# A change to a kernel

A Trainium2 kernel in Tile. Each change is traced through the code before it is run; then its result is given, and at the end why.

## The inputs

From the reference program:

~~~python
D_MODEL = 1024
BATCH = 1
SEQ = 512
DEPTH = 2
GRID_W = 64
CTX_LEN = 256
N_EVEN = (DEPTH + 1) // 2
N_ODD = DEPTH // 2
MLA_HEADS = 8
MLA_Q_RANK = 384
MLA_KV_RANK = 256
MLA_NOPE = 64
MLA_ROPE = 32
MLA_V = 64
MLA_QK = MLA_NOPE + MLA_ROPE
GQA_HEADS = 8
GQA_KV_HEADS = 2
GQA_DIM = 64
EVEN_SPLITS = (MLA_Q_RANK, MLA_KV_RANK, MLA_ROPE, GQA_HEADS * GQA_DIM,
               GQA_KV_HEADS * GQA_DIM, GQA_KV_HEADS * GQA_DIM)
EVEN_IN = sum(EVEN_SPLITS)
EVEN_MIX = MLA_HEADS * MLA_V + GQA_HEADS * GQA_DIM
MLSTM_HEADS = 8
MLSTM_QK = 64
MLSTM_V = 128
MLSTM_CONV = 3
MLSTM_CHUNK = 64
ODD_SPLITS = (2 * MLSTM_HEADS * MLSTM_QK, MLSTM_HEADS * MLSTM_V, MLSTM_HEADS * MLSTM_V, 4 * MLSTM_HEADS)
ODD_IN = sum(ODD_SPLITS)
D_FF = 2816
FFN_CONV = 3
Q_BLOCK = 128
ROPE_THETA = 10000.0
EPS = 1e-6
CHUNK = 64
N_A_LAYERS = DEPTH // 2
N_B_LAYERS = DEPTH - N_A_LAYERS
D_RNN = D_MODEL
N_LRU_BLOCKS = 8
LRU_BLOCK = D_RNN // N_LRU_BLOCKS
CONV_WIDTH = 4
LRU_C = 8.0
N_HEADS = 8
def setup_inputs(seed=0):
    out = dict(first_inputs(seed))
    for name, value in second_inputs(seed + 1).items():
        if name != "x":
            out[name + "_2"] = value
    return out
def setup_inputs(seed=0):
    import zlib
    import numpy as np
    out = dict(_drawn_inputs(seed))
    spreads = {}
    factors = {'norm1_g': 3.262,
     'ffn_conv_b': 7.068,
     'mla_qa_g': 8.0,
     'mla_kva_g': 7.062,
     'mla_q_g': 8.0,
     'mla_k_g': 8.0,
     'gqa_q_g': 8.0,
     'gqa_k_g': 8.0,
     'ml_conv_b': 7.579,
     'ml_out_g': 2.991,
     'ffn1_norm_2': 4.966,
     'ffn2_norm_2': 5.804,
     'mix_norm_2': 3.497,
     'rec_b_a_2': 8.0,
     'rec_b_x_2': 8.0,
     'kv_norm_2': 4.44,
     'k_norm_2': 8.0,
     'q_norm_2': 8.0,
     'lambda_q1_2': 6.787,
     'lambda_q2_2': 12.041,
     'sub_norm_2': 131.707}
    for name, (base, spread) in spreads.items():
        noise = np.random.default_rng([zlib.crc32(name.encode()), seed]).standard_normal(out[name].shape)
        drawn = base * np.exp(spread * noise) if base else spread * noise
        out[name] = __import__('jax').numpy.asarray(drawn.astype(out[name].dtype))
    for name, factor in factors.items():
        out[name] = (out[name] * factor).astype(out[name].dtype)
    return out
~~~

## The kernel

This version passes the check below. Parts that the changes do not touch are left out, as marked.

~~~python
import math
from contextlib import ExitStack
import numpy as np
import concourse.bacc as _bacc
import concourse.bass as bass
import concourse.tile as tile
from concourse import mybir
from concourse.bass_utils import run_bass_kernel_spmd
from concourse.masks import make_identity
F32 = mybir.dt.float32
F32R = mybir.dt.float32r
AF = mybir.ActivationFunctionType
ALU = mybir.AluOpType
AX = mybir.AxisListType
PSUM = bass.MemoryType.PSUM
DRAM = bass.MemoryType.DRAM
P = 128
D = 1024
NK = 8
T = 512
TC = 256
TT = T + TC
# ... lines 23 to 37 left out
def colblock(w, c0, n=P):
    return w[:, c0:c0 + n].rearrange("(k p) n -> p k n", p=P)
class Stream:
# ... lines 41 to 43 left out
        self.st, self.hl = {}, {}
    def add(self, key, ap, raw=False):
        self.req.append((key, ap, raw))
# ... lines 47 to 49 left out
        t = self.pool.tile([P, 1024], F32, tag="ws", bufs=self.nst, name=f"ws{j}")
        v = t[:, :a * b].rearrange("p (a b) -> p a b", b=b)
        self.nc.sync.dma_start(v, ap)
        self.st[j] = (t, a, b)
# ... lines 54 to 74 left out
    def advance(self, i, held):
        last = min(i - held + self.nhl - (1 if held else 2), len(self.req) - 1)
# ... lines 77 to 81 left out
    def get(self, key, held=0, lazy=False):
        i = self.i
        assert self.req[i][0] == key, (self.req[i][0], key)
        self.i += 1
        if lazy:
            assert i < self.ns
        else:
            self.advance(i, held)
        return self.hl.pop(i)
class Kernel:
    def __init__(self, tc, I, es):
        self.tc, self.nc, self.I, self.es = tc, tc.nc, I, es
        nc = self.nc
        self.cp = es.enter_context(tc.tile_pool(name="cp", bufs=1))
# ... lines 96 to 102 left out
        self.dp = es.enter_context(tc.tile_pool(name="dp", bufs=1, space=DRAM))
        self.ws = Stream(nc, self.wp, 3, 4)
        self.ada_plan, self.ada_run = [], []
# ... lines 106 to 108 left out
    def pool(self, name, side=None):
        s = ExitStack()
        p = s.enter_context(self.tc.tile_pool(name=name, bufs=1, side=side))
        return s, p
    def psum(self, **bufs):
        if self.psx is not None:
            self.psx.close()
        self.psx = ExitStack()
        self.ps = self.psx.enter_context(self.tc.tile_pool(name=self.nm("ps"), bufs=1, space=PSUM))
        self.pbufs = bufs or dict(E=1, M=2)
    def bank(self, tag):
        p, n = (self.ps2, 2) if tag == "D" else (self.ps, self.pbufs[tag])
        return p.tile([P, 2, 512] if tag in "DET" else [P, 512], F32, tag=tag, bufs=n, name=self.nm(tag))
    def dbl(self):
        self.nd += 1
        return self.bank("E" if "E" in self.pbufs and self.nd % 3 == 0 else "D")
    def mps(self):
# ... lines 126 to 131 stand in the diff
        make_identity(nc, self.ident)
        self.ones = cp.tile([P, P], F32, name="ones")
        nc.vector.memset(self.ones, 1.0)
        self.mhalf = cp.tile([P, 32], F32, name="mhalf")
        nc.vector.memset(self.mhalf, -0.5)
    def vectors(self):
# ... lines 138 to 141 left out
        row = P
        o = 0
        for name, n in VECS:
# ... lines 145 to 150 left out
            done = 0
            while done < n:
                if row == P:
# ... lines 154 to 158 left out
                    row = 0
# ... lines 160 to 169 left out
    def vcols(self, first):
        nc = self.nc
        for t, c0, n in self.vgroups[:1] if first else self.vgroups[1:]:
            q = self.mps()
            nc.tensor.transpose(q[:, :n], t[:n, :], self.ident[:n, :n])
            nc.vector.tensor_copy(self.VC[:, c0:c0 + n], q[:, :n])
    def v(self, name, i, n=1):
        o = self.vo[name] + i
        return self.VC[:, o:o + n]
# ... lines 179 to 185 left out
    def split(self, hi, lo, src, eng="v", scale=None):
        nc = self.nc
        if scale is None:
            nc.scalar.activation(hi, src, AF.Copy)
            (nc.vector if eng == "v" else nc.gpsimd).tensor_tensor(lo, src, hi, ALU.subtract)
        else:
            nc.scalar.activation(hi, src, AF.Copy, scale=scale)
            nc.vector.scalar_tensor_tensor(lo, src, scale, hi.bitcast(F32), ALU.mult, ALU.subtract)
    def fm(self, outs, w, x, nk=NK, k0=0, kw=0, first=True, last=True):
# ... lines 195 to 222 left out
    def rcols(self, acc, nt, eps=EPS, dim=D, tag="M"):
# ... lines 224 to 250 left out
    def deferred(self, gname, g0, eps=EPS):
# ... lines 252 to 255 left out
        d.acc = self.p512.tile([P, T], F32, tag="acc", bufs=1, name=self.nm("acc"))
# ... lines 257 to 284 left out
    def down512(self, key, gi, hs, scale, on_x=None):
# ... lines 286 to 304 left out
    def swiglu(self, key, d, on_x):
# ... lines 306 to 308 left out
        for gi, (m0, nm) in enumerate(GROUPS):
            for m in range(m0, m0 + nm):
# ... lines 311 to 315 left out
                w = self.ws.get((key, "u", m))
                self.fm([(q[:, 1], sl)], w, d.x)
                if d.rB is None:
# ... lines 319 to 324 left out
                hs[m] = self.htiles()
                self.split(hs[m][0], hs[m][1], b)
# ... lines 327 to 339 stand in the diff
                a, z = k == 0, (j == nreq - 1 and kk == kc - 1)
                for t, o in zip(tiles, outs):
                    s = slice(t * P, (t + 1) * P)
                    nc.tensor.matmul(o, xh[:, off + k, s], wh[:, kk], start=a, stop=False)
                    nc.tensor.matmul(o, xh[:, off + k, s], wl[:, kk], start=False, stop=False)
                    nc.tensor.matmul(o, xl[:, off + k, s], wh[:, kk], start=False, stop=z)
            self.ada(ada)
    def plan_nat(self, key, w, c0, n, kc, hooks={}, ada=0):
        nk = w.shape[0] // P
        for j in range(nk // kc):
            if j in hooks:
                hooks[j]()
            self.ws.add((key, j), w[j * kc * P:(j + 1) * kc * P, c0:c0 + n].rearrange("(k p) n -> p k n", p=P))
            self.plan_ada(ada)
    def rec_consts(self):
# ... lines 355 to 357 left out
        y, w, s, s2, acc, e = t
# ... lines 359 to 377 left out
        I, ws = self.I, self.ws
# ... lines 379 to 406 left out
    def wout_end(self, key, x, evac, last=None):
# ... lines 408 to 416 left out
    def rec(self, d, on_x):
# ... lines 418 to 420 left out
        R = rp.tile([P, NK, T], F32, name="R")
        X = rp.tile([P, NK, T], F32, name="X")
# ... lines 423 to 425 left out
        A = p5.tile([P, NK, T], F32, tag="al", bufs=2, name="A")
# ... lines 427 to 472 left out
        after = {4: (0,), 5: (1,), 6: (2,),7:(3,),8:(4,),9:(5,), 10: (6, 7)}
# ... lines 474 to 567 left out
        I = self.I
# ... lines 569 to 576 left out
        nc, I = self.nc, self.I
        es, kp = self.pool("kp", "right")
        self.Kd = self.dp.tile([T, 16, 2, 64], F32, name="Kd")
# ... lines 580 to 582 left out
        raw, late = {}, []
# ... lines 584 to 603 left out
        hooks = {}
        for key in (("wk", 0), ("wk", 1), ("wv", 0), ("wv", 1)):
# ... lines 606 to 625 left out
        nc, cp, I = self.nc, self.cp, self.I
# ... lines 627 to 644 left out
        I = self.I
# ... lines 646 to 648 left out
    def diff(self, d, on_x):
        nc, I = self.nc, self.I
# ... lines 651 to 653 left out
        sc = ap.tile([P, 4, 16], F32, name="qsc")
# ... lines 655 to 660 left out
        kn, V, O = {}, {}, {}
        def load_v(h):
            V[h] = ap.tile([P, 4, P], F32, tag="dv", bufs=2, name=self.nm("dv"))
# ... lines 664 to 675 left out
        st = [dict() for h in range(8)]
# ... lines 677 to 698 left out
        units = [(h, i) for h in range(8) for i in range(4)]
        U = [dict(W=(i + 1) * P) for h, i in units]
        def S_(u):
# ... lines 702 to 709 left out
        def X(u):
# ... lines 711 to 722 left out
        def R(u):
# ... lines 724 to 729 left out
        def Tr(u):
# ... lines 731 to 734 left out
        def Cp(u):
# ... lines 736 to 738 left out
        def PV(u):
# ... lines 740 to 746 left out
        def Ev(u):
            h, i = units[u]
            if i == 0:
                O[h] = ap.tile([P, 4, P], F32, tag="do", bufs=2, name=self.nm("do"))
            nc.scalar.activation(O[h][:, i], U[u].pop("o"), AF.Copy, scale=U[u].pop("r")[:, 0:1])
        def piece(h, p, b):
# ... lines 753 to 761 left out
        def preT(u):
# ... lines 763 to 767 left out
        def preH(u):
            for src, hi, lo in U[u].get("pre", ()):
                nc.scalar.activation(hi, src, AF.Copy)
        def preL(u):
# ... lines 772 to 785 left out
        def n4(h):
            st[h]["f"] = b = self.bank("B")
            for t in range(4):
                nc.tensor.transpose(b[:, t * P:(t + 1) * P], O[h][:, t], self.ident)
        def n5h(h):
            nc.scalar.activation(hl[0][:, h], st[h]["f"], AF.Copy, scale=g)
        def n5l(h):
            nc.vector.scalar_tensor_tensor(hl[1][:, h], st[h].pop("f"), g, hl[0][:, h].bitcast(F32), ALU.mult,
                                           ALU.subtract)
        def last(f):
            return lambda u: f(units[u][0]) if units[u][1] == 3 else None
        def first(p):
            for src, hi, lo in piece(0, p, self.mps()):
                nc.scalar.activation(hi, src, AF.Copy)
# ... lines 800 to 806 stand in the diff
                nc.vector.scalar_tensor_tensor(r2, d.r[:, :4], 1.0 / 64, d.r[:, :4], ALU.mult, ALU.mult)
                nc.vector.tensor_scalar(r8, d.r[:, :4], 0.125, None, ALU.mult)
            for t in range(4):
# ... lines 810 to 813 left out
                else:
                    nc.scalar.activation(q, src, AF.Copy)
# ... lines 816 to 822 left out
        self.psum(A=1, B=2, V=1)
        preT(-1)
        S_(0)
        preH(-1)
        preL(-1)
        def bg(u):
            if u < 8:
# ... lines 830 to 838 stand in the diff
            nc.vector.tensor_tensor(self.xT[:, n], q, self.xT[:, n], ALU.add)
            on_x(n)
# ... lines 841 to 843 left out
    def ada_consts(self):
# ... lines 845 to 848 left out
        self.S4 = cp.tile([P, 8, 4], F32R, name="S4")
        self.split(self.S4[:, :, 0:2], self.S4[:, :, 2:4], self.S2)
        self.fold = cp.tile([4, 2], F32, name="fold")
        nc.vector.tensor_tensor(self.fold, self.ident[0:4, 0:2], self.ident[0:4, 2:4], ALU.add)
# ... lines 853 to 902 stand in the diff
        return self.A[layer][:, i, who:who + 1]
    def scale_cols(self, layer, piece, gname, name):
        t = self.cp.tile([P, 8, 2], F32, name=name)
        g = self.v(gname, layer * 8, 8).unsqueeze(2).to_broadcast([P, 8, 2])
        self.nc.vector.scalar_tensor_tensor(t, self.A[layer][:, piece * 8:piece * 8 + 8], 1.0, g, ALU.add, ALU.mult)
        return t
    def parts(self, ctx):
        r = [(0, slice(0, T), lambda n: self.xT[:, n])]
        if ctx:
            r.append((1, slice(T, TT), lambda n: self.cT[:, n]))
        return r
# ... lines 914 to 920 left out
    def mod_sq(self, part, n):
        nc = self.nc
        who, s, x = part
        acc = self.acc[:, s]
# ... lines 925 to 932 left out
        for p, part in enumerate(self.halves(ctx)):
# ... lines 934 to 936 left out
                q = (self.mps() if p and i < 2 else self.bank("D")[:, 0])[:, :w]
# ... lines 938 to 947 left out
    def plan_cffn(self, layer, ada=()):
        self.ada_jobs(*ada)
        I = self.I
# ... lines 951 to 965 left out
    def cffn(self, layer, x, ctx, on_x, z, znext):
# ... lines 967 to 970 left out
        key = ("cf", layer)
        for gi, (m0, nm) in enumerate(GROUPS):
            for m in range(m0, m0 + nm):
                q = self.dbl()
                if ctx:
                    c = [self.mps()] if m else [self.mps(), self.bank("A")]
                    c = [c[i % len(c)][:, i * TC:(i + 1) * TC] for i in range(2)]
                jobs = []
                for i, kk in enumerate(("cg", "cu")):
                    outs = [(q[:, i], lat)]
                    if ctx:
                        outs.append((c[i], cs))
                    elif m == 0:
                        outs = [(q[:, i, h[1]], h[1]) for h in self.halves(False)]
# ... lines 985 to 1006 left out
    def cdown(self, layer, gi, hs, ctx, on_x, znext):
# ... lines 1008 to 1010 left out
        key = ("cf", layer)
# ... lines 1012 to 1017 left out
        split = gi == 3 and znext is not None
        parts = self.parts(ctx)
        for n in range(NK - NLAST if split else NK):
            w = self.ws.get((key, "d", gi, n))
            q = self.dbl()
            outs = [(q[:, i, :s.stop - s.start], s) for i, (who, s, x) in enumerate(parts)]
            mm(w, outs)
            for p, (o, _) in zip(parts, outs):
                self.add_to(p, n, o, layer, 5)
                if gi == 3:
                    on_x(p, n)
        if split:
            w = [self.ws.get((key, "d", gi, NK - NLAST + i), i) for i in range(NLAST)]
            self.last_ones(ctx, lambda i, s, q: mm(w[i], [(q, s)]), lambda p, n, q: self.add_to(p, n, q, layer, 5),
                           znext, on_x)
    def x_tile(self, t):
# ... lines 1034 to 1041 stand in the diff
        r = pool.tile([P, 6], F32, name="xr")
        q = {}
        def sq(t):
            h = raw[:, t].rearrange("p (u n) -> p u n", u=2)
# ... lines 1046 to 1048 left out
            m = self.tmp(2, tag="mb", bufs=3)
            nc.vector.tensor_tensor(m[:, 0:1], ss[:, t, 0:1], ss[:, t, 1:2], ALU.add)
            nc.vector.tensor_scalar(m[:, 0:1], m[:, 0:1], 1.0 / D, EPS, ALU.mult, ALU.add)
            nc.gpsimd.tensor_tensor(r[:, t:t + 1], m[:, 0:1], self.mhalf[:, 0:1], ALU.pow)
        def tr(t):
            nc.vector.tensor_scalar(raw[:, t], raw[:, t], r[:, t:t + 1], None, ALU.mult)
            q[t] = self.dbl().rearrange("p a b -> p (a b)")
            for n in range(NK):
                nc.tensor.transpose(q[t][:, n * P:(n + 1) * P], raw[:, t, n * P:(n + 1) * P], self.ident)
        def cp(t):
            if t % 2:
                nc.vector.tensor_copy(raw[:, t], q.pop(t))
            else:
# ... lines 1062 to 1093 stand in the diff
        for k in range(2):
            self.ws.add(("ak", k), wk[k * P:(k + 1) * P].unsqueeze(1))
# ... lines 1096 to 1101 stand in the diff
    @staticmethod
    def pipeline(n, stages, tail=None):
        for u in range(n + max(l for l, _ in stages)):
            for lag, f in stages:
                if 0 <= u - lag < n:
                    f(u - lag)
            if tail is not None and u >= n:
                tail(u - n)
    @staticmethod
    def finals(units, fin):
        last = len(set(t for _, t in units)) - 1
        def once(f):
            def g(u):
                if units[u][1] == last:
                    f(units[u][0])
            return g
        return tuple((5 + i, once(f)) for i, f in enumerate(fin))
    def six(self):
        ds = [self.dbl() for _ in range(3)]
        return [d[:, i] for d in ds for i in range(2)]
    def attn(self):
        nc, I = self.nc, self.I
        esC, pC = self.pool("attC", "right")
        scM = pC.tile([P, 6, 8], F32, name="scM")
        kr6 = pC.tile([P, 6, 32], F32, name="kr6")
        esO, pO = self.pool("attO", "right")
        O = pO.tile([P, 6, D], F32, name="attO")
        esG, pG = self.pool("attG", "right")
        G = pG.tile([P, 6, 512], F32, name="rawG")
        G2 = pG.tile([P, 6, 256], F32, name="rawG2")
        scG = pG.tile([P, 6, 8], F32, name="scG")
        M2 = pG.tile([P, 6, 256], F32, name="rawM2")
        esD, pD = self.pool("attD", "right")
        Kd = pD.tile([P, 6, 2, 2, 64], F32, name="gkd")
        esM, pM = self.pool("attM", "right")
        M = pM.tile([P, 6, 384], F32, name="rawM")
        es7, p7 = self.pool("p7", "left")
        x = (p7.tile([P, NK, TT], F32R, name="x7h"), p7.tile([P, NK, TT], F32R, name="x7l"))
        for t in range(6):
            nc.sync.dma_start(O[:, t], self.x_tile(t))
        self.consts()
        self.vcols(True)
        self.ada_consts()
        self.start(x, O, pM)
# ... lines 1146 to 1150 left out
        g_gk = self.bcast(I["gqa_k_g"][0], 64, "ggk", pD)
        tq = self.rope_loads(pD, "rope64_c", "rope64_s", 64, 4, "tq")
# ... lines 1153 to 1158 stand in the diff
            self.headms(q, 8, 64, ss[:, :8])
# ... lines 1160 to 1166 stand in the diff
                a = self.tmp(512, tag="tb").rearrange("p (h n) -> p h n", n=64)
                self.rope(a, qv, tq[0][:, t], tq[1][:, t], 2, "ta", out2=qv)
                a = self.tmp(512, tag="tb")[:, 0:128].rearrange("p (h n) -> p h n", n=64)
                self.rope(a, kv, tk[0][:, t], tk[1][:, t], 2, "ta", out2=kv)
# ... lines 1171 to 1178 stand in the diff
            self.rope_gain(tk, g_gk, 2)
            self.rope_gain(tmq, g_mq[:, 64:96], 2)
            self.rope_gain(tmk, g_mk[:, 64:96], 2)
        ss = pC.tile([P, 6, 2], F32, name="lss")
        r = pC.tile([P, 6, 2], F32, name="lr")
        LM, LN = (M, M2), (384, 256)
        def lstat(t, i):
            s = self.tmp(512, tag="sq")
            nc.scalar.activation(s[:, :LN[i]], LM[i][:, t], AF.Square, accum_out=ss[:, t, i:i + 1])
        def lnorm(i):
            self.powm(r[:, :, i], ss[:, :, i], 1.0 / LN[i], EPS, 6)
            for t in range(6):
# ... lines 1191 to 1202 stand in the diff
                        nc.vector.tensor_copy(dst[:, t, d0:d0 + m], o[t][:, c0:c0 + m])
                    else:
                        nc.scalar.activation(dst[:, t, d0:d0 + m], o[t][:, c0:c0 + m], AF.Copy)
                if g == 2:
                    lstat(t, 0)
            if g == 2:
                lnorm(0)
        es7.close()
        esL, pL = self.pool("attL", "left")
        lh = pL.tile([P, 5, TT], F32R, name="lath")
        ll = pL.tile([P, 5, TT], F32R, name="latl")
        esg, pg = self.pool("attg", "left")
        kh = pg.tile([P, 2, TT], F32R, name="gkh")
        kl = pg.tile([P, 2, TT], F32R, name="gkl")
        for c in range(3):
            b = self.dbl().rearrange("p a b -> p (a b)")
# ... lines 1219 to 1237 stand in the diff
            if h % 2 or i == 1:
                return []
# ... lines 1240 to 1245 left out
            for t in range(t0, t1):
                nc.tensor.transpose(b[:, (t - t0) * P:(t - t0 + 1) * P], G[:, t, h // 2 * P:(h // 2 + 1) * P], self.ident)
# ... lines 1248 to 1263 left out
        def scores_g(h, t, b, c0, c1):
# ... lines 1265 to 1267 left out
        def prep_m(h, i, b):
# ... lines 1269 to 1271 left out
            if i < 2:
                for t in range(4):
                    nc.tensor.transpose(b[0:96, t * P:(t + 1) * P], (Q, K)[i][:, t, h], self.ident)
                return [(b[0:96], [z[0:96, i, 0:T] for z in qk])]
            for j in range(4):
                nc.tensor.transpose(b[0:96, j * P:(j + 1) * P], (Q, K)[j // 2][:, 4 + j % 2, h], self.ident)
            return [(b[0:96].rearrange("p (i q) -> p i q", i=2), [z[0:96, :, T:] for z in qk])]
        def scores_m(h, t, b, c0, c1):
            (qh, kh_), (ql, kl_) = ((z[:, 0], z[:, 1]) for z in st[8 + h]["qk"])
            ts_ = slice(t * P, (t + 1) * P)
            o = b[:, c0:c1]
# ... lines 1283 to 1289 stand in the diff
            U = [dict(W=768 if t < 4 else 256) for h, t in units]
            def S(u):
                h, t = units[u]
                d = U[u]
                d["s"] = b = self.bank("D").rearrange("p a b -> p (a b)")
                if t == 4 and h < 7:
                    U[u - 1]["pre"] = prep(h + 1, 2, b[:, 0:512])
                if d["W"] == 768:
                    scores(h, t, b, 0, 512)
                scores(h, t, b, 512, 768)
            def X(u):
                h, t = units[u]
# ... lines 1302 to 1310 left out
            def R(u):
                z = U[u]["z"]
                nc.vector.reciprocal(z[:, 0:1], z[:, 0:1])
            def Tr(u):
# ... lines 1315 to 1331 left out
            def PV(u):
                h, t = units[u]
                d = U[u]
                d["o"] = q = self.bank("V")[:, 0:64]
                p = d.pop("p")
                j0 = 6 - d["W"] // P
                for j in range(j0, 6):
                    nc.tensor.matmul(q, p[:, j * P:(j + 1) * P], value(h, j), start=j == j0, stop=j == 5)
            def Ev(u):
                h, t = units[u]
                d = U[u]
                nc.vector.tensor_scalar(O[:, t, c0 + h * 64:c0 + h * 64 + 64], d.pop("o"), d.pop("z")[:, 0:1], None,
                                        ALU.mult)
            def preT(u):
                h, t = units[u]
                if t < 2 and h < 7:
                    U[u]["pre"] = prep(h + 1, t, self.bank("A"))
            def preH(u):
                for src, dst, *g in U[u].get("pre", ()):
                    nc.scalar.activation(dst[0], src, AF.Copy, scale=g[0] if g else 1.0)
            def preL(u):
                for src, dst, *g in U[u].pop("pre", ()):
                    if g:
                        nc.vector.scalar_tensor_tensor(dst[1], src, g[0], dst[0].bitcast(F32), ALU.mult, ALU.subtract)
                    else:
                        nc.vector.tensor_tensor(dst[1], src, dst[0], ALU.subtract)
            for i in range(3):
                U[0]["pre"] = prep(0, i, self.bank("AAV"[i]))
# ... lines 1360 to 1370 stand in the diff
        Q = pN.tile([P, 6, 8, 96], F32, name="mq")
        K = pN.tile([P, 6, 8, 96], F32, name="mk")
        V = pN.tile([P, 6, 8, 64], F32, name="mv")
        w = [self.ws.get(("aq", k), k) for k in range(3)]
        late = None
        for t in range(6):
            b = self.dbl()
            bf = b.rearrange("p a b -> p (a b)")
            s = slice(t * P, (t + 1) * P)
            for k in range(3):
                wh, wl = w[k][0][:, 0], w[k][1][:, 0]
                for c0, c1 in ((0, 512), (512, 768)):
# ... lines 1383 to 1404 left out
        for t in range(6):
# ... lines 1406 to 1427 left out
            kp = self.tmp(32, tag="kp").unsqueeze(1)
            krv = kr.unsqueeze(1)
            if t < 4:
                self.rope(kp, krv, tmk[0][:, t], tmk[1][:, t], 2, "kp2")
            else:
                nc.vector.tensor_tensor(kp, krv, g_mk[:, 64:96].unsqueeze(1), ALU.mult)
            if late is not None:
                late()
            def late(t=t, r8=r8, kp=kp, bv=bv):
                nc.vector.tensor_tensor(K[:, t, :, 0:64], bv[:, :, 0], r8.unsqueeze(2).to_broadcast([P, 8, 64]),
                                        ALU.mult)
                nc.gpsimd.tensor_tensor(K[:, t, :, 64:96], kp.to_broadcast([P, 8, 32]),
                                        r8.unsqueeze(2).to_broadcast([P, 8, 32]), ALU.mult)
        late()
        esL.close()
        esm, pm = self.pool("attm", "right")
        run(prep_m, scores_m, lambda h, j: V[:, j, h], scM, 0)
        esm.close()
        esN.close()
        self.O = O
        return esO, esC
    def attn_out(self, esO, openx, z, done):
        nc = self.nc
        openx()
# ... lines 1452 to 1494 stand in the diff
        w = I["ml_w_in"][0]
        for c in (4, 5, 6, 7, 0, 1, 2, 3):
# ... lines 1497 to 1499 left out
        for h in range(2):
            self.plan_nat(("mv", h), w, 1024 + h * 512, 512, 2, ada=2)
# ... lines 1502 to 1504 left out
    def ml_gates(self, x, pg):
        nc, I = self.nc, self.I
        R = 40
        st = []
# ... lines 1509 to 1524 left out
        f, i, e, F, U = (pg.tile([R, TT], F32, name=f"mg{k}") for k in "fieFU")
# ... lines 1526 to 1529 left out
        nc.scalar.activation(e, e, AF.Exp, scale=-1.0)
# ... lines 1531 to 1571 left out
    def ml_in(self, x, es7, z, openx):
        nc, I = self.nc, self.I
# ... lines 1574 to 1581 left out
        def job(c, lazy=False):
            q = self.dbl()
            outs = [(q[:, 0], lat)] + ([(q[:, 1, :TC], cs)] if c >= 4 else [])
# ... lines 1585 to 1596 left out
        first = [job(4, True), job(5, True)]
        self.fm_side(first, x, z.late)
        self.esc.close()
        self.acc = self.px.tile([P, T], F32, name="accm")
# ... lines 1601 to 1603 left out
        for c in (6, 7, 0, 1, 2, 3):
            outs, w = job(c)
# ... lines 1606 to 1626 left out
    def ml_heads(self, x, esi, pi, es7, openx):
        nc = self.nc
        esp, pp = self.pool("mlp", "left")
        st = [dict() for h in range(8)]
        units = [(h, j) for h in range(8) for j in range(4)]
        U = [dict(c=TC + P * j, Wf=TC + P * (j + 1), Wb=P * (4 - j) + TC) for h, j in units]
        def til(shape, tag, bufs, dt=F32, pool=None):
# ... lines 1634 to 1692 left out
        def M(u):
# ... lines 1694 to 1706 left out
        def R(u):
# ... lines 1708 to 1713 left out
        def Tr(u):
# ... lines 1715 to 1723 left out
        def PV(u):
# ... lines 1725 to 1740 left out
        def n3(h):
            O = st[h]["O"]
            nc.vector.tensor_tensor(O, O, st[h].pop("r")[:, :4].unsqueeze(2).to_broadcast([P, 4, P]), ALU.mult)
        def n4(h):
            st[h]["f"] = b = self.bank("B")
            O = st[h].pop("O")
# ... lines 1747 to 1757 left out
        def last(f):
            return at(3, f)
# ... lines 1760 to 1775 left out
        self.psum(T=1, V=1, B=1)
# ... lines 1777 to 1790 left out
        self.psum(M=2, A=2)
        part = self.parts(False)[0]
# ... lines 1793 to 1803 left out
    def main(self, out):
        nc, tc, es, I = self.nc, self.tc, self.es, self.I
        f1, f2 = "ffn1_w_%s_2", "ffn2_w_%s_2"
        def plan_sw(key, f, layer):
            self.plan_swiglu(key, I[f % "gate"][layer], I[f % "up"][layer], I[f % "down"][layer])
        self.plan_start()
        self.plan_attn()
        self.plan_cffn(0, ada=((0, 5), (1, 1), (1, 0), (1, 2), (1, 4)))
        self.plan_mlstm(ada=(3, 5))
# ... lines 1813 to 1816 left out
        self.plan_kv()
        plan_sw("c", f1, 1)
        self.plan_diff()
        plan_sw("d", f2, 1)
        self.vectors()
        esO = self.attn()
        def openx():
            self.px = es.enter_context(tc.tile_pool(name="px", bufs=1))
            self.xT = self.px.tile([P, NK, T], F32, name="xT")
            self.esc, pc = self.pool("pc", "left")
            self.cT = pc.tile([P, NK, TC], F32, name="cT")
            self.acc = pc.tile([P, TT], F32, name="accm")
        z = self.mod_norm(0, 4, 3, "norm2_g", True)
        x7 = []
        def done():
# ... lines 1832 to 1838 stand in the diff
        self.cffn(0, x7[:2], True, self.mod_sq, z, z1)
        esh.close()
        z1.run(x7)
        def open5():
            self.p512 = es.enter_context(tc.tile_pool(name="p512", bufs=1))
# ... lines 1844 to 1860 left out
        d5.acc = d4.acc
# ... lines 1862 to 1883 left out
    def mod_norm(self, layer, psc, psh, gname, ctx):
# ... lines 1885 to 1887 left out
        z.r, z.q, ts = {}, {}, {}
# ... lines 1889 to 1929 left out
        def run(x):
            z.x = x
            chunks(0, x, (0, 1))
            stats(1)
            chunks(0, x, (2, 3))
            diag(1)
            chunks(0, x, (4, 5, 6, 7))
# ... lines 1937 to 1940 left out
        z.stats, z.bcast, z.run, z.late = stats, bcast, run, late
# ... lines 1942 to 1947 left out
def axial(n_tokens, rot):
    rows = n_tokens // 64
    row = np.repeat(np.arange(rows), 64).astype(np.float32)
# ... lines 1951 to 1987 left out
~~~

## The check

Each version is built for the chip and then run in the instruction-level simulator with its race detector on. The run must end, and the outputs must be finite and agree with the reference within bounds. A version can fail by a data race, a semaphore race, a deadlock, NaN or inf, wrong values, a read of memory that it has not written, or a refusal by the build. The simulator fills memory that was never written with NaN and refuses most reads of bytes that still belong to an earlier tile. Tile gives a tile its slot at its first write; tiles of one tag take their slots in the order in which the code first writes them, while other ready work may be reordered; a deadlock over slots is found when the kernel is built. The race detector takes semaphore waits and drains, with what follows from them, as order. Queue order serves between TensorE's matmuls and transposes, except in the row-tile case below; on another engine it does not order a compute instruction's write after an earlier compute instruction's read, whatever the distance. It also counts as data races, when nothing orders them, two engines on one PSUM bank and 32-partition quadrant, reads included; two matmuls from different row tiles of one tiling mode into one bank and quadrant; and two Pool instructions in which different Q7 cores both read or both write the same 16 partitions, the cores being counted from each operand's start partition. A wait on an engine's compute instruction covers its earlier compute instructions. Most reads of SBUF or PSUM bytes last written under another tensor's name are refused, padding included.

## Change 1, to the kernel above

~~~diff
--- before.py
+++ after.py
@@ -126,6 +126,8 @@
         return self.bank("M")
     def tmp(self, n, dt=F32, tag=None, bufs=2):
         return self.tp.tile([P, n], dt, tag=tag or f"t{n}", bufs=bufs, name=self.nm("t"))
+    def warm(self, func):
+        self.nc.scalar.activation(self.tmp(2, tag="mb", bufs=3), self.ones[:, 0:2], func)
     def consts(self):
         nc, cp = self.nc, self.cp
         self.ident = cp.tile([P, P], F32, name="ident")
@@ -327,13 +329,15 @@
                 if m == m0 and gi:
                     self.down512(key, gi - 1, hs, 0.5)
         self.down512(key, 3, hs, 0.5, on_x)
-    def nat(self, key, nreq, x, tiles, outs, off=0, hooks={}, ada=0):
+    def nat(self, key, nreq, x, tiles, outs, off=0, hooks={}, extra={}, ada=0):
         nc = self.nc
         xh, xl = x
         for j in range(nreq):
             if j in hooks:
                 hooks[j]()
             wh, wl = self.ws.get((key, j))
+            if j in extra:
+                extra[j]()
             kc = wh.shape[1]
             for kk in range(kc):
                 k = j * kc + kk
@@ -800,7 +804,7 @@
                 nc.vector.tensor_tensor(lo, src, hi, ALU.subtract)
         for h in range(2):
             o = self.four()
-            hooks = {1: lambda: first(1), 2: lambda: first(2), 3: lambda: first(0)} if h else {}
+            hooks = {1: lambda: first(1), 2: lambda: first(2), 3: lambda: (first(0), self.warm(AF.Exp))} if h else {}
             self.nat(("wq", h), 4, d.x, range(4), o, hooks=hooks)
             if h == 0:
                 self.stat1(d)
@@ -830,9 +834,9 @@
                 (qnorm if u % 2 else qsq)(1, u // 2)
             if u == 8:
                 late[0]()
-        self.pipeline(len(units), ((3, Cp), (1, preH), (8, last(n5h)), (0, X), (1, R), (1, preL), (8, last(n5l)),
+        self.pipeline(len(units), ((3, Cp), (1, preH), (9, last(n5h)), (0, X), (1, R), (1, preL), (9, last(n5l)),
                                    (5, Ev), (5, last(n1)), (6, last(n2)), (7, last(n3)), (0, bg),
-                                   (-1, S_), (0, preT), (7, last(n4)), (2, Tr), (4, PV)),
+                                   (-1, S_), (0, preT), (8, last(n4)), (2, Tr), (4, PV)),
                       lambda i: self.wout_k("wo", hl, i) if i < NK - 1 else None)
         self.psum()
         def evac(n, q):
@@ -853,50 +857,50 @@
         self.A = [cp.tile([P, 48, 2], F32, name=f"ada{i}") for i in range(2)]
         self.pending = []
     def ada_jobs(self, *pieces):
-        for p in pieces:
-            for h in p[2:] or (0, 1):
-                for j in range(4):
-                    self.ada_plan.append((p[0], p[1], h, j))
-                    self.ada_run.append((p[0], p[1], h, j))
+        for layer, piece, *part in pieces:
+            for c0, n in (part,) if part else ((0, 4), (4, 4)):
+                for j in range(n):
+                    self.ada_plan.append((layer, piece, c0, n, j))
+                    self.ada_run.append((layer, piece, c0, n, j))
     def plan_ada(self, n):
         for i in range(min(n, len(self.ada_plan))):
-            layer, piece, h, j = self.ada_plan.pop(0)
-            c0 = piece * D + h * 512
-            w = self.I["ada_w"][layer]
-            self.ws.add(("ada", layer, piece, h, j),
-                        w[j * 2 * P:(j + 1) * 2 * P, c0:c0 + 512].rearrange("(k p) n -> p k n", p=P))
+            job = self.ada_plan.pop(0)
+            layer, piece, c0, n, j = job
+            k = 8 // n
+            o = piece * D + c0 * P
+            self.ws.add(("ada",) + job, self.I["ada_w"][layer][j * k * P:(j + 1) * k * P, o:o + n * P]
+                        .rearrange("(k p) n -> p k n", p=P))
     def ada(self, n, flush=True):
         nc = self.nc
         for i in range(n):
             if not self.ada_run or self.ws.req[self.ws.i][0] != ("ada",) + self.ada_run[0]:
                 return
-            layer, piece, h, j = self.ada_run.pop(0)
+            layer, piece, c0, n, j = job = self.ada_run.pop(0)
             if j == 1:
                 self.ada_flush()
             if j == 0:
                 self.ada_q = self.bank("A" if "A" in self.pbufs else "M")
-            q = self.ada_q
-            w = self.ws.get(("ada", layer, piece, h, j))
-            for kk in range(2):
-                k = 2 * j + kk
-                nc.tensor.matmul(q[0:4], self.S4[:, k], w[0][:, kk], start=k == 0, stop=False)
-                nc.tensor.matmul(q[0:4], self.S4[:, k], w[1][:, kk], start=False, stop=k == 7)
-            if j == 3:
+            q = self.ada_q[0:4, :n * P]
+            w = self.ws.get(("ada",) + job)
+            for kk in range(8 // n):
+                k = 8 // n * j + kk
+                nc.tensor.matmul(q, self.S4[:, k], w[0][:, kk], start=k == 0, stop=False)
+                nc.tensor.matmul(q, self.S4[:, k], w[1][:, kk], start=False, stop=k == 7)
+            if j == n - 1:
                 row = self.tmp(512, tag="arow", bufs=1)
-                nc.scalar.activation(row[0:4], q[0:4], AF.Copy)
-                self.pending.append((layer, piece, h, row))
+                nc.scalar.activation(row[0:4, :n * P], q, AF.Copy)
+                self.pending.append((layer, piece * 8 + c0, n, row))
                 if flush:
                     self.ada_flush()
     def ada_flush(self):
         nc = self.nc
-        for layer, piece, h, row in self.pending:
+        for layer, i, n, row in self.pending:
             q = self.bank("A" if "A" in self.pbufs else "M")
-            for j in range(4):
+            for j in range(n):
                 nc.tensor.matmul(q[:, 2 * j:2 * j + 2], row[0:4, j * P:(j + 1) * P], self.fold, start=True, stop=True)
-            i = piece * 8 + h * 4
-            b = self.v("ada_b", layer * 48 + i, 4)
-            nc.vector.tensor_tensor(self.A[layer][:, i:i + 4], q[:, 0:8].rearrange("p (j u) -> p j u", u=2),
-                                    b.unsqueeze(2).to_broadcast([P, 4, 2]), ALU.add)
+            b = self.v("ada_b", layer * 48 + i, n)
+            nc.vector.tensor_tensor(self.A[layer][:, i:i + n], q[:, 0:2 * n].rearrange("p (j u) -> p j u", u=2),
+                                    b.unsqueeze(2).to_broadcast([P, n, 2]), ALU.add)
         self.pending = []
     def mod(self, layer, piece, n, who):
         i = piece * 8 + n
@@ -1034,8 +1038,8 @@
         I = self.I
         return I["x"][0, t * P:(t + 1) * P, :] if t < 4 else I["ctx"][0, (t - 4) * P:(t - 3) * P, :]
     def plan_start(self):
-        self.ada_jobs((0, 1, 0), (0, 0, 0), (0, 1, 1), (0, 0, 1), (0, 2), (0, 4), (0, 3))
-        self.plan_ada(8)
+        self.ada_jobs(*((0, p, c0, 2) for c0 in (0, 2, 4, 6) for p in (1, 0)), (0, 2), (0, 4), (0, 3))
+        self.plan_ada(6)
     def start(self, x, raw, pool):
         nc = self.nc
         ss = pool.tile([P, 6, 2], F32, name="xss")
@@ -1062,32 +1066,33 @@
                 nc.scalar.activation(raw[:, t], q.pop(t), AF.Copy)
         self.pipeline(6, ((0, sq), (1, tr), (2, cp)))
         self.a10 = pool.tile([P, 8, 2], F32, name="a10")
-        self.start_half(x, raw, 0)
-    def start_half(self, x, raw, h):
-        nc = self.nc
-        self.ada(8, False)
+        self.start_part(x, raw, 0)
+    def start_part(self, x, raw, c0):
+        nc = self.nc
+        self.ada(2 if c0 else 4, False)
         self.ada_flush()
-        s = slice(4 * h, 4 * h + 4)
-        g = self.v("norm1_g", 4 * h, 4).unsqueeze(2).to_broadcast([P, 4, 2])
-        nc.vector.scalar_tensor_tensor(self.a10[:, s], self.A[0][:, 8 + 4 * h:12 + 4 * h], 1.0, g, ALU.add, ALU.mult)
+        s = slice(c0, c0 + 2)
+        g = self.v("norm1_g", c0, 2).unsqueeze(2).to_broadcast([P, 2, 2])
+        nc.vector.scalar_tensor_tensor(self.a10[:, s], self.A[0][:, 8 + c0:10 + c0], 1.0, g, ALU.add, ALU.mult)
         ts = {}
-        def affine(i):
-            n = 4 * h + i
-            ts[i] = self.tmp(TT, tag="ca", bufs=3)
-            out = ts[i].rearrange("p (t s) -> p t s", s=P)
+        def affine(n):
+            ts[n] = self.tmp(TT, tag="ca", bufs=3)
+            out = ts[n].rearrange("p (t s) -> p t s", s=P)
             for who, c in ((0, slice(0, 4)), (1, slice(4, 6))):
                 nc.vector.tensor_scalar(out[:, c], raw[:, c, n * P:(n + 1) * P], self.a10[:, n, who:who + 1],
                                         self.mod(0, 0, n, who), ALU.mult, ALU.add)
-        def parts(i):
-            self.split(x[0][:, 4 * h + i], x[1][:, 4 * h + i], ts.pop(i))
-        self.pipeline(4, ((0, affine), (1, parts)))
+        for n in (c0, c0 + 1):
+            affine(n)
+        for n in (c0, c0 + 1):
+            self.split(x[0][:, n], x[1][:, n], ts.pop(n))
+        if c0 < 6:
+            self.ada(2, False)
     def plan_attn(self):
         I = self.I
         w = I["att_w_in"][0]
         for g, (c0, n) in enumerate(((672, 384), (1056, 384), (0, 384), (384, 288))):
-            self.plan_nat(("ai", g), w, c0, n, 2, hooks={} if g else {2: lambda: self.plan_ada(8)},
-                          ada=(0, 2, 2, 0)[g])
-        self.plan_ada(8)
+            self.plan_nat(("ai", g), w, c0, n, 2, hooks={} if g else {j: lambda n=n: self.plan_ada(n) for j, n in ((1, 4), (2, 4), (3, 2))},
+                          ada=(0, 1, 1, 1)[g])
         wq, wk = I["mla_w_qb"][0], I["mla_w_kvb"][0]
         for k in range(3):
             self.ws.add(("aq", k), wq[k * P:(k + 1) * P].unsqueeze(1))
@@ -1096,6 +1101,8 @@
         wo = I["att_w_out"][0]
         for n in range(NK):
             self.ws.add(("ao", n), colblock(wo, n * P))
+            if n < 6:
+                self.plan_ada(2)
             if n == 0:
                 for t in range(6):
                     self.ws.add(("x1", t), self.x_tile(t).unsqueeze(1), raw=True)
@@ -1153,6 +1160,7 @@
         tk = self.rope_loads(pD, "rope64_c", "rope64_s", 64, 4, "tk")
         tmq = self.rope_loads(pC, "rope32_c", "rope32_s", 32, 4, "tmq")
         tmk = self.rope_loads(pC, "rope32_c", "rope32_s", 32, 4, "tmk")
+        gscales = []
         def gnorm(t):
             q, k = G[:, t], G2[:, t, 0:128]
             ss = self.tmp(16, tag="ss16")
@@ -1160,7 +1168,6 @@
             self.headms(k, 2, 64, ss[:, 8:10])
             r = self.tmp(16, tag="rh16")
             self.powm(r[:, :10], ss[:, :10], 1.0 / 64, EPS, 10)
-            nc.vector.tensor_scalar(scG[:, t], r[:, :8], 0.125, None, ALU.mult)
             qv, kv = q.rearrange("p (h n) -> p h n", n=64), k.rearrange("p (h n) -> p h n", n=64)
             rk = r[:, 8:10].unsqueeze(2).to_broadcast([P, 2, 64])
             if t < 4:
@@ -1171,8 +1178,16 @@
             else:
                 nc.vector.tensor_tensor(qv, qv, g_gq.unsqueeze(1).to_broadcast([P, 8, 64]), ALU.mult)
                 nc.vector.tensor_tensor(kv, kv, g_gk.unsqueeze(1).to_broadcast([P, 2, 64]), ALU.mult)
-            for u in range(2):
-                (nc.vector if u else nc.gpsimd).tensor_tensor(Kd[:, t, :, u], kv, rk, ALU.mult)
+            def scales():
+                nc.vector.tensor_scalar(scG[:, t], r[:, :8], 0.125, None, ALU.mult)
+                for u in range(2):
+                    (nc.vector if u else nc.gpsimd).tensor_tensor(Kd[:, t, :, u], kv, rk, ALU.mult)
+            gscales.append(scales)
+        def gstep(t):
+            if gscales:
+                gscales.pop()()
+            if t < 6:
+                gnorm(t)
         def tables():
             nc.vector.tensor_tensor(g_mq[:, 0:64], g_mq[:, 0:64], g_mk[:, 0:64], ALU.mult)
             self.rope_gain(tq, g_gq, 2)
@@ -1191,12 +1206,14 @@
                 nc.gpsimd.tensor_scalar(LM[i][:, t], LM[i][:, t], r[:, t, i:i + 1], 1.0, ALU.mult, ALU.mult)
         cuts = (((G, 0, 0, 384),), ((G, 384, 0, 128), (G2, 0, 128, 256)),
                 ((M, 0, 0, 384),), ((M2, 0, 0, 256), (kr6, 0, 256, 32)))
-        hooks = ({2: lambda: self.start_half(x, O, 1)}, {0: lambda: (self.vcols(False), tables())},
-                 {j: lambda t=j: gnorm(t) for j in range(4)}, {0: lambda: gnorm(4), 1: lambda: gnorm(5)})
+        hooks = ({j: lambda j=j: self.start_part(x, O, 2 * j) for j in (1, 2, 3)}, {})
+        extra = ({}, {0: lambda: (self.vcols(False), tables())}, {j: lambda t=j: gstep(t) for j in range(4)},
+                 {j: lambda t=j + 4: gstep(t) for j in range(3)})
         for g, cut in enumerate(cuts):
             n = sum(c[3] for c in cut)
             o = self.six()
-            self.nat(("ai", g), 4, x, range(6), [b[:, :n] for b in o], hooks=hooks[g], ada=(0, 2, 2, 0)[g])
+            self.nat(("ai", g), 4, x, range(6), [b[:, :n] for b in o], hooks=hooks[g > 0], extra=extra[g],
+                     ada=(0, 1, 1, 1)[g])
             for t in range(6):
                 for dst, d0, c0, m in cut:
                     if t % 2:
@@ -1219,19 +1236,18 @@
             for t in range(6):
                 nc.tensor.transpose(b[:, t * P:(t + 1) * P], M[:, t, c * P:(c + 1) * P], self.ident)
             self.split(lh[:, c], ll[:, c], b[:, :TT], scale=self.v("mla_qa_g", c))
-            self.ada(2)
         esM.close()
         for c in range(2):
             b = self.dbl().rearrange("p a b -> p (a b)")
             for t in range(6):
                 nc.tensor.transpose(b[:, t * P:(t + 1) * P], Kd[:, t, c].rearrange("p u n -> p (u n)"), self.ident)
             self.split(kh[:, c], kl[:, c], b[:, :TT])
-            self.ada(2)
         esD.close()
-        for t in range(6):
-            lstat(t, 1)
-        lnorm(1)
         st = {}
+        def kv_norm():
+            for t in range(6):
+                lstat(t, 1)
+            lnorm(1)
         def prep_g(h, i, b):
             if (i == 1 and 2 <= h < 4) or (i == 2 and h == 3):
                 return lat_kv(h, i, b)
@@ -1283,7 +1299,7 @@
             nc.tensor.matmul(o, qh[0:96, ts_], kh_[0:96, c0:c1], start=True, stop=False)
             nc.tensor.matmul(o, qh[0:96, ts_], kl_[0:96, c0:c1], start=False, stop=False)
             nc.tensor.matmul(o, ql[0:96, ts_], kh_[0:96, c0:c1], start=False, stop=True)
-        def run(prep, scores, value, sc, c0):
+        def run(prep, scores, value, sc, c0, then=None):
             self.psum(A=2, B=1, V=1)
             esW, pW = self.pool(self.nm("attW"), "left")
             units = [(h, t) for h in range(8) for t in range(6)]
@@ -1360,11 +1376,14 @@
                 preH(0)
                 preL(0)
             S(0)
+            if then is not None:
+                then()
             self.pipeline(len(units), ((2, CpB), (1, preH), (0, X), (1, R), (2, CpA), (4, Ev), (1, preL),
                                        (-1, S), (0, preT), (1, Tr), (3, PV)))
             esW.close()
             self.psum()
-        run(prep_g, scores_g, lambda h, j: G2[:, j, 128 + h // 4 * 64:192 + h // 4 * 64], scG, 512)
+        run(prep_g, scores_g, lambda h, j: G2[:, j, 128 + h // 4 * 64:192 + h // 4 * 64], scG, 512,
+            kv_norm)
         esg.close()
         esG.close()
         esN, pN = self.pool("attN", "right")
@@ -1452,43 +1471,44 @@
         eh, ph = self.pool("aoh", "left")
         xh = ph.tile([P, NK, TT], F32R, name="aoxh")
         xl = ph.tile([P, NK, TT], F32R, name="aoxl")
+        w0 = self.ws.get(("ao", 0))
+        self.ada(2, False)
         for t in range(6):
             b = self.dbl().rearrange("p a b -> p (a b)")
             for n in range(NK):
                 nc.tensor.transpose(b[:, n * P:(n + 1) * P], self.O[:, t, n * P:(n + 1) * P], self.ident)
+            self.load_x1(t)
             o = slice(t * P, (t + 1) * P)
             self.split(xh[:, :, o], xl[:, :, o], b.rearrange("p (n q) -> p n q", q=P))
         for e in esO:
             e.close()
+        self.psum(M=2, A=2)
         parts = self.parts(True)
         for n in range(NK - NLAST):
-            w = self.ws.get(("ao", n))
+            w = self.ws.get(("ao", n)) if n else w0
             q = self.bank("D")
             outs = ((q[:, 0], slice(0, T)), (q[:, 1, :TC], slice(T, TT)))
             self.fm(outs, w, (xh, xl))
-            if n == 0:
-                self.load_x1()
+            if n:
+                self.ada(2, False)
             for p, (o, _) in zip(parts, outs):
                 self.add_to(p, n, o, 0, 2)
                 self.mod_sq(p, n)
+        self.ada_flush()
         w = [self.ws.get(("ao", NK - NLAST + i), i) for i in range(NLAST)]
         self.last_ones(True, lambda i, s, q: self.fm([(q, s)], w[i], (xh, xl)),
                        lambda p, n, q: self.add_to(p, n, q, 0, 2), z, self.mod_sq)
         done()
         eh.close()
-    def load_x1(self):
-        nc = self.nc
-        for t in range(6):
-            w = self.ws.get(("x1", t))[:, 0]
-            q = self.dbl().rearrange("p a b -> p (a b)")
-            for n in range(NK):
-                nc.tensor.transpose(q[:, n * P:(n + 1) * P], w[:, n * P:(n + 1) * P], self.ident)
-            o = self.xT[:, :, t * P:(t + 1) * P] if t < 4 else self.cT[:, :, (t - 4) * P:(t - 3) * P]
-            qv = q.rearrange("p (n s) -> p n s", s=P)
-            if t % 2:
-                nc.vector.tensor_copy(o, qv)
-            else:
-                nc.scalar.activation(o, qv, AF.Copy)
+    def load_x1(self, t):
+        nc = self.nc
+        w = self.ws.get(("x1", t), 1)[:, 0]
+        q = self.dbl().rearrange("p a b -> p (a b)")
+        for n in range(NK):
+            nc.tensor.transpose(q[:, n * P:(n + 1) * P], w[:, n * P:(n + 1) * P], self.ident)
+        o = self.xT[:, :, t * P:(t + 1) * P] if t < 4 else self.cT[:, :, (t - 4) * P:(t - 3) * P]
+        qv = q.rearrange("p (n s) -> p n s", s=P)
+        nc.gpsimd.tensor_copy(o, qv)
     def plan_mlstm(self, ada=()):
         I, ws = self.I, self.ws
         self.ada_jobs(*((1, p) for p in ada))
@@ -1832,7 +1852,6 @@
             es7, p7 = self.pool("p7b", "right")
             x7[:] = p7.tile([P, NK, TT], F32R, name="x7h"), p7.tile([P, NK, TT], F32R, name="x7l"), es7
             z.run(x7)
-        self.psum(M=2, A=2)
         self.attn_out(esO, openx, z, done)
         esh, self.hp = self.pool("hp0", "right")
         z1 = self.mod_norm(1, 1, 0, "norm1_g", True)
~~~

### Trace

1. The diff, hunk by hunk.
- `warm`: a ScalarE activation of `self.ones[:, 0:2]` into a fresh `mb` tile.
- `nat`: a new `extra` dict, called after `ws.get`.
- `diff`: `warm(AF.Exp)` in a hook; `n4` goes from lag 7 to 8, `n5h`/`n5l` from 8 to 9.
- `ada_jobs`/`plan_ada`/`ada`/`ada_flush`: a job is now `(layer, piece, c0, n, j)`, and `n` requests cover `n` column blocks.
- `plan_start`/`start_part`: quarters instead of halves; `raw`, `x`, tag `ca`, `a10`.
- `plan_attn`: new counts of ada requests, some now between the `ao` requests.
- `gnorm`/`gstep`: the writes of `scG` and `Kd` are put off by one step.
- The latent section: `ada(2)` calls removed, and the `lstat(t, 1)`/`lnorm(1)` work moves into `kv_norm`, run through `then`.
- `attn_out`: `w0` is held, ada calls are added, `load_x1(t)` is interleaved, and `psum(M=2, A=2)` moves in from `main`.
- `load_x1`: evacuation by VectorE/ScalarE becomes `nc.gpsimd.tensor_copy(o, qv)`.

2. `warm`. Its tile is `[P, 2]`, tag `mb`, three slots, the shape that `self.tmp(2, tag="mb", bufs=3)` in `start` uses. `ones` is filled by memset in `consts`. Nothing reads the result, and the release follows the one write. This closes.

3. Ada shapes. For n=2, `k = 4`: rows `j*512` to `(j+1)*512`, 256 columns, staged as 4x256 = 1024 fp32, which fits the `[P, 1024]` stage tile. For n=4 it is 2x512, again 1024. The matmul index is `8 // n * j + kk`: j=0 gives 0 to 3 and j=1 gives 4 to 7 for n=2, so `start=k == 0` and `stop=k == 7` each fall once. The output is `q[0:4, :256]`, the row holds two blocks, and the flush loop runs `range(2)` with `q[:, 0:4]` read as two pairs. This closes.

4. Do plan and run keep the same order? `plan_start` makes 8 quarter jobs of 2 requests (16), then three pieces of two halves of 4 (24), 40 in all. The plan emits 6, then 4, 4, 2 from the hooks of group 0, so 16. On the run side `start_part(0)` takes 4 and then 2 at its end, part 2 takes 2+2, part 4 takes 2+2, and part 6 takes 2, again 16. Groups 1 to 3 add one per request, 12, reaching 28. `ao` adds 2 for each n below 6, reaching 40. The `get` assertion on keys holds over the printed counts.

5. `arow` has one slot. In `start_part(0)`, the first job pends its row at j=1; the second job's j=1 calls `ada_flush` before it allocates a row. The old row's readers are therefore emitted before the new first write. This closes.

6. `start_part(2)` reads `A[0]` columns 10 and 11 (piece 1) and, through `mod`, 2 and 3 (piece 0). The trailing `ada(2)` of part 0 computed the first, the leading `ada(2)` of part 2 the second, and `ada_flush` writes both before the affine. Tag `ca` has three slots for two live tiles. The x blocks of part c0=2 are 2 and 3; request j=1 of `nat` uses k=2 and 3, and the hook runs before it. At j=3, blocks 6 and 7 are ready in the same way. This closes.

7. `gstep`. Steps 0 to 3 run in group 2, steps 4, 5 and 6 in group 3. At t=0 the list is empty; at t=3 the scales of 2 are popped and gnorm(3) is issued; at t=6 only the scales of 5 are popped. Six writes of `Kd` and `scG` result, all before the transposes of `Kd`. The closure keeps `r`, `kv` and `rk` of its own call, and the `rh16` tile (two slots by default) is released after those reads, before gnorm(t+1) needs a third. This closes.

8. `kv_norm` is emitted after `S(0)` of the first run. It rescales `M2`, which `lat_kv` reads from h=2 on, so the earliest transpose comes later in the code. The pool `attG` that holds `M2` closes after the run. Nothing is left over here.

9. The lags in `diff`. Head 6 reaches its n5 at u=27+9=36, and head 7 at 31+9=40. The tail starts at u=32, and `wout_k(..., i)` for i=6 comes at 38; i stays below 7. If k is the head, head 6's halves are written two steps before. The body of `wout_k` is left out, so no finer claim is made.

10. `attn_out`, the pool change. By step 4, 28 requests have run before `ao`: 16 quarters, then (0,2) both halves (8) and (0,4) first half (4). The `ada(2, False)` after `w0` therefore does j=0 and j=1 of (0,4) second half, with `ada_q` in bank "M" of the pool that `run` reopened by `self.psum()`. Then `self.psum(M=2, A=2)` closes that pool. At n=1, `ada(2, False)` does j=2 and j=3 on the same `self.ada_q`: an accumulation carried into a tile whose pool is closed. Is it refused, or does the release merely wait for these accessors? Releases depend on all accessors, yet what the builder does with a tile of a closed pool is not printed. This remains a second possible fault, uncertain in kind.

11. `load_x1`. Lines: `q = self.dbl().rearrange(...)`, then `nc.tensor.transpose(q[...], w[...], self.ident)`, then `qv = q.rearrange("p (n s) -> p n s", s=P)` and `nc.gpsimd.tensor_copy(o, qv)`. Where is `q`? `dbl` returns `bank("D")` or `bank("E")`. E comes from `self.ps`, opened with `space=PSUM`; D comes from `ps2`, whose opening line is left out, but TensorE transposes and matmuls write it, and the Trainium skill's PSUM page says TensorE's only output is PSUM. So `qv` is a PSUM operand on GpSimd.

12. Is that operand legal? The Trainium skill's PSUM page says that GpSimd cannot read or write PSUM, and that the compiler back end's verifier rejects any GpSimd instruction with a PSUM operand. The code names `nc.gpsimd` outright, not `nc.any`, so no other engine can be picked. The other gpsimd use in the diff's changed lines, `Kd[:, t, :, u]` from `kv` and `rk`, has SBUF operands. The removed code used `nc.vector.tensor_copy` and `nc.scalar.activation`, both engines with PSUM read ports. All six calls of the new form, t=0 to 5, are affected, whatever the schedule.

13. The rest of `attn_out`: `w0` stays held over two ada gets made with held=0. Each such get advances to at most i+4-2 = i+2, so three entries and `w0` take at most the four `hl` slots, and the x1 gets pass held=1. No slot excess shows.

14. Weighing. The GpSimd read of PSUM in `load_x1` is certain, independent of order and data, and is met while the kernel is built, before any simulated instruction. The `ada_q` use across the pool change is possible, and its effect rests on unseen behaviour. The other places close. The forecast is a refusal by the build because of `nc.gpsimd.tensor_copy(o, qv)`.

Verdict before the run: the build refuses it (chance of passing: 3 in 100).

### Result

The version was refused by the build.

~~~text
ValueError: I-5341 (InstTensorCopy): ins[0], tensor 'D_1130_5332', is in PSUM, which the Pool engine (nc.gpsimd) cannot read or write, and the compiler refuses it. Issue this instruction on nc.vector or nc.scalar, or give it a tensor in SBUF
  line 1993, in build: k.main(out)
  line 1855, in main: self.attn_out(esO, openx, z, done)
  line 1480, in attn_out: self.load_x1(t)
  line 1511, in load_x1: nc.gpsimd.tensor_copy(o, qv)
~~~

## Trying a fix

Steps 11 and 12 found this fault: ins[0] of InstTensorCopy I-5341, 'D_1130_5332', is the `D` bank behind `qv`, read by `nc.gpsimd.tensor_copy(o, qv)` in `load_x1`. The copy needs an engine with a PSUM port; alternating VectorE and ScalarE keeps the change's interleaving.

~~~diff
--- before.py
+++ after.py
@@ -1509,5 +1509,8 @@
         o = self.xT[:, :, t * P:(t + 1) * P] if t < 4 else self.cT[:, :, (t - 4) * P:(t - 3) * P]
         qv = q.rearrange("p (n s) -> p n s", s=P)
-        nc.gpsimd.tensor_copy(o, qv)
+        if t % 2:
+            nc.vector.tensor_copy(o, qv)
+        else:
+            nc.scalar.activation(o, qv, AF.Copy)
     def plan_mlstm(self, ada=()):
         I, ws = self.I, self.ws
~~~

Both engines can read PSUM, and the operands and shapes are those of the copies before the change, so this refusal goes. No new tile or slot is added. The main risk is the fault it may have hidden: `self.ada_q` takes matmuls at n=1 after `self.psum(M=2, A=2)` has closed its pool, as step 10 counted. Slots of held streamed weights are a smaller risk. The patch is certain for the message, less so for the whole check. Chance of passing: 62 in 100.

The patched version passed the check.

The run confirms that the refusal is gone and that no fault behind it trips the check; the patched version was not run on a chip. The patch cures the fault without undoing the change as a whole, and adds no ordering line. It gives up only the move of these six copies to GpSimd. `load_x1(t)` stays interleaved, and the carry of `self.ada_q` past `self.psum(M=2, A=2)`, the forecast's main risk, passed too.

## Why change 1 failed

The deciding rule is in the build's message and on the Trainium skill's PSUM page: GpSimd can neither read nor write PSUM. Before the change these lines were protected because odd t was evacuated by `nc.vector.tensor_copy(o, qv)` and even t by `nc.scalar.activation(o, qv, AF.Copy)`, and both engines can read PSUM.

On a chip. The build refuses this version, so no program exists and nothing reaches a chip.

The trace in hindsight. Steps 11 and 12 decided it.

Step 7's "Six writes of `Kd` and `scG`" is short: the six `scales` calls write `scG` six times and `Kd` twelve times, for u=0 and u=1.

Step 10's second fault did not show. The build of the failing version stopped in `load_x1`, before `self.psum(M=2, A=2)`; the patched version keeps both the `ada(2, False)` ahead of that call and the one at n=1, and passed. Step 8 rested on the left-out `lat_kv`, step 9 on the left-out `wout_k`, and step 13 on the partly left-out `advance`; no fault showed there either.

To carry over. When a change moves an evacuation copy to `nc.gpsimd`, trace the source tile to its pool: a tile that a TensorE transpose or matmul writes is in PSUM, which GpSimd can neither read nor write.
